# A change to a kernel

A Trainium2 kernel in Tile. Each change is traced through the code before it is run; then its result is given, and at the end why.

## The inputs

From the reference program:

~~~python
D_MODEL = 1024
BATCH = 1
SEQ = 256
DEPTH = 2
N_HEADS = 16
HEAD_DIM = D_MODEL // N_HEADS
D_FF = 4 * D_MODEL
N_MIXERS = 2
N_A_LAYERS = (DEPTH + 1) // 2
N_B_LAYERS = DEPTH // 2
NUM_BUCKETS = 32
MAX_DISTANCE = 128
MOBA_BLOCK = 256
MOBA_TOPK = 3
MOBA_Q_CHUNK = 64
DSA_Q_LORA = 256
DSA_KV_LORA = 256
IDX_HEADS = 8
IDX_DIM = 64
DSA_TOPK_MAX = 256
DSA_Q_CHUNK = 128
DSA_IN_DIM = DSA_Q_LORA + DSA_KV_LORA + IDX_DIM + IDX_HEADS
EPS = 1e-6
NEG = -1e30
kernel_name = "hybrid_moba_dsa_decoder"
_drawn_inputs = setup_inputs
def setup_inputs(seed: int = 0) -> dict:
    key = jax.random.key(seed)
    ks = jax.random.split(key, 20)
    D, H, Dh = D_MODEL, N_HEADS, HEAD_DIM
    nrm = lambda k, shape, s: jax.random.normal(k, shape, jnp.float32) * s
    gain = lambda k, shape: 1.0 + 0.05 * jax.random.normal(k, shape, jnp.float32)
    return {
        "x": nrm(ks[0], (BATCH, SEQ, D), 1.0),
        "rel_bias": nrm(ks[1], (NUM_BUCKETS, H), 0.2),
        "ln_attn": gain(ks[2], (DEPTH, D)),
        "ln_mlp": gain(ks[3], (DEPTH, D)),
        "moba_w_qkv": nrm(ks[4], (N_A_LAYERS, D, 3 * D), D ** -0.5),
        "moba_w_o": nrm(ks[5], (N_A_LAYERS, D, D), D ** -0.5),
        "dsa_w_in": nrm(ks[6], (N_B_LAYERS, D, DSA_IN_DIM), D ** -0.5),
        "dsa_g_q": gain(ks[7], (N_B_LAYERS, DSA_Q_LORA)),
        "dsa_g_kv": gain(ks[8], (N_B_LAYERS, DSA_KV_LORA)),
        "dsa_w_uq": nrm(ks[9], (N_B_LAYERS, DSA_Q_LORA, H * Dh), DSA_Q_LORA ** -0.5),
        "dsa_w_qi": nrm(ks[10], (N_B_LAYERS, DSA_Q_LORA, IDX_HEADS * IDX_DIM), DSA_Q_LORA ** -0.5),
        "dsa_w_uk": nrm(ks[11], (N_B_LAYERS, H, Dh, DSA_KV_LORA), DSA_KV_LORA ** -0.5),
        "dsa_w_uv": nrm(ks[12], (N_B_LAYERS, H, DSA_KV_LORA, Dh), DSA_KV_LORA ** -0.5),
        "dsa_w_o": nrm(ks[13], (N_B_LAYERS, H * Dh, D), (H * Dh) ** -0.5),
        "mlp_w_up": nrm(ks[14], (DEPTH, D, D_FF), D ** -0.5),
        "mlp_w_down": nrm(ks[15], (DEPTH, D_FF, D), 0.5 * D_FF ** -0.5),
        "final_norm": gain(ks[16], (D,)),
    }
def setup_inputs(seed=0):
    import zlib
    import numpy as np
    out = dict(_drawn_inputs(seed))
    spreads = {}
    factors = {'dsa_g_kv': 3.604}
    for name, (base, spread) in spreads.items():
        noise = np.random.default_rng([zlib.crc32(name.encode()), seed]).standard_normal(out[name].shape)
        drawn = base * np.exp(spread * noise) if base else spread * noise
        out[name] = __import__('jax').numpy.asarray(drawn.astype(out[name].dtype))
    for name, factor in factors.items():
        out[name] = (out[name] * factor).astype(out[name].dtype)
    return out
~~~

## The kernel

This version passes the check below.

~~~python
import math
from contextlib import ExitStack
import numpy as np
import concourse.bass as bass
import concourse.tile as tile
from concourse import mybir
from concourse._compat import with_exitstack
import concourse._compat as _compat
def _warn_once_fixed(msg, *args, **kwargs):
    kwargs.pop("level", None)
_compat.warn_once_per_call_stack = _warn_once_fixed
_compat.log.warn_once_per_call_stack = _warn_once_fixed
try:
    import concourse.bass as _b
    _b.log.warn_once_per_call_stack = _warn_once_fixed
except Exception:
    pass
F32 = mybir.dt.float32
F32R = mybir.dt.float32r
AF = mybir.ActivationFunctionType
OP = mybir.AluOpType
PSUM = bass.MemoryType.PSUM
DRAM = bass.MemoryType.DRAM
D = 1024
S = 256
H = 16
DH = 64
FF = 4096
NB = 32
MAXD = 128
CQ = 256
CKV = 256
IH = 8
ID = 64
CIN = CQ + CKV + ID + IH
TOPK = 64
EPS = 1e-6
NEG = -1e30
TAKEN = -3e38
BW = 384
KT = D // 128
NRAW = 2
NHL = 4
@with_exitstack
def decoder_kernel(ctx: ExitStack, tc: tile.TileContext, x, rel_bias, ln_attn, ln_mlp, moba_w_qkv, moba_w_o,
                   dsa_w_in, dsa_g_q, dsa_g_kv, dsa_w_uq, dsa_w_qi, dsa_w_uk, dsa_w_uv, dsa_w_o,
                   mlp_w_up, mlp_w_down, final_norm, onehot, future, ident_in, out):
    nc = tc.nc
    sb = ctx.enter_context(tc.tile_pool(name="sb", bufs=1))
    pp = ctx.enter_context(tc.tile_pool(name="pp", bufs=1, space=PSUM))
    dd = ctx.enter_context(tc.tile_pool(name="dd", bufs=1, space=DRAM))
    def view(t, off, ap):
        return bass.AP(tensor=t.tensor, offset=t.offset + off, ap=ap)
    ctx.enter_context(tc.manual_schedule())
    ALL = slice(None)
    QUARTERS = ((0, 0), (1, 0), (0, 1), (1, 1))
    def tok(t):
        return slice(t * 128, (t + 1) * 128)
    def half(hf):
        return slice(hf * 512, (hf + 1) * 512)
    def shaped(t, shape):
        if len(shape) == 2:
            return t
        names = " ".join(f"d{i}" for i in range(len(shape) - 1))
        return t.rearrange(f"p ({names}) -> p {names}", **{f"d{i}": n for i, n in enumerate(shape[1:])})
    def split(hi, lo, src, eng=None):
        nc.scalar.activation(hi, src, AF.Copy)
        (eng or nc.vector).tensor_tensor(lo, src, hi.bitcast(F32), op=OP.subtract)
    class Chunk:
        def __init__(self, shape, src, parts=4, whole=False, eng=None):
            self.shape, self.src, self.parts, self.whole, self.eng = shape, src, parts, whole, eng
            self.done = False
        def load(self, pieces=None):
            n = math.prod(self.shape[1:])
            self.raw = shaped(sb.tile([128, n], F32, name="raw", tag="raw", bufs=NRAW, padded_shape=[128, 2048]),
                              self.shape)
            n = self.shape[1] // len(self.src)
            for i, s in enumerate(self.src):
                nc.sync.dma_start(self.raw[:, i * n:(i + 1) * n], s)
        def pieces(self):
            if self.whole:
                return [lambda: None]
            n = math.prod(self.shape[1:])
            self.hl = tuple(shaped(sb.tile([128, n], F32R, name=nm, tag=nm, bufs=NHL, padded_shape=[128, 2048]),
                                   self.shape) for nm in ("wh", "wl"))
            n, m = self.shape[1], self.shape[2]
            if n % self.parts == 0:
                n //= self.parts
                cuts = [(ALL, slice(i * n, (i + 1) * n)) for i in range(self.parts)]
            else:
                k = self.parts // n
                cuts = [(ALL, i, slice(j * (m // k), (j + 1) * (m // k))) for i in range(n) for j in range(k)]
            return [lambda c=c: split(self.hl[0][c], self.hl[1][c], self.raw[c], self.eng) for c in cuts]
    chunks = []
    loaded, opened = [0], [0]
    pending = []
    def load_to(n):
        while loaded[0] < min(n, len(chunks)):
            chunks[loaded[0]].load()
            loaded[0] += 1
    def feed(n):
        for _ in range(n):
            if pending:
                pending.pop(0)[1]()
    def open_to(n):
        while opened[0] < min(n, len(chunks)):
            i = opened[0]
            if i >= NHL and not chunks[i - NHL].done:
                return
            ps = chunks[i].pieces()
            for k, p in enumerate(ps):
                last = k == len(ps) - 1 and not chunks[i].whole
                pending.append((i, lambda p=p, last=last, i=i: (p(), load_to(i + 1 + NRAW) if last else None)))
            opened[0] += 1
    def use(i, lazy=False):
        open_to(i + NHL)
        while pending and (not lazy or pending[0][0] <= i):
            feed(1)
        assert opened[0] > i
        return chunks[i].hl
    def finish(*ids):
        for i in ids:
            chunks[i].done = True
    def add(*a, **k):
        chunks.append(Chunk(*a, **k))
        return len(chunks) - 1
    def rows(w, r0, n=2, width=D, pitch=D, c0=0):
        return view(w, r0 * pitch + c0, [[pitch, 128], [128 * pitch, n], [1, width]])
    cV = [add([128, 2, D], [rows(moba_w_qkv, c * 256 + 128 * i, 1, D, 3 * D, 2 * D) for i in range(2)])
          for c in range(4)]
    cQK = [add([128, 2 * KT, 128], [rows(moba_w_qkv, 0, KT, 128, 3 * D, n * D + j * 128) for n in range(2)])
           for j in range(8)]
    cO0 = [add([128, 2, D], [rows(moba_w_o, c * 256)]) for c in range(4)]
    NU = FF // 256
    UK_STEP = 8
    def add_mlp(l):
        up, dn, uk = [], [], None
        for c in range(NU):
            up.append(add([128, KT, 256], [rows(mlp_w_up, l * D, KT, 256, FF, c * 256)]))
            if c > 1:
                dn.append(add([128, 2, D], [rows(mlp_w_down, l * FF + (c - 2) * 256)]))
            if l == 0 and c == UK_STEP:
                uk = add([128, 8, 256], [rows(dsa_w_uk, 0, 8, 256, 256)], whole=True)
        for c in (NU - 2, NU - 1):
            dn.append(add([128, 2, D], [rows(mlp_w_down, l * FF + c * 256)]))
        return up, dn, uk
    cUp0, cDn0, cUk = add_mlp(0)
    cInQ = add([128, KT, CQ], [rows(dsa_w_in, 0, KT, CQ, CIN, 0)])
    cIdx = add([128, KT, ID + IH], [rows(dsa_w_in, 0, KT, ID + IH, CIN, CQ + CKV)], parts=2)
    cQi = add([128, 2, IH * ID], [rows(dsa_w_qi, 0, 2, 512, 512)], parts=2)
    cInKV = add([128, KT, CKV], [rows(dsa_w_in, 0, KT, CKV, CIN, CQ)])
    cUv = add([128, 2, D], [view(dsa_w_uv, ck * 128 * DH, [[DH, 128], [CKV * DH, H], [1, DH]]) for ck in range(2)])
    cUq = add([128, 2, D], [rows(dsa_w_uq, 0)], eng=nc.gpsimd)
    cO1 = [add([128, 2, D], [rows(dsa_w_o, c * 256)]) for c in range(4)]
    cUp1, cDn1, _ = add_mlp(1)
    cFn = add([128, 1, D], [view(final_norm, 0, [[0, 128], [D, 1], [1, D]])], whole=True)
    X = [sb.tile([128, D], F32, name=f"x{t}") for t in range(2)]
    for hf in range(2):
        nc.sync.dma_start(X[0][:, half(hf)], view(x, hf * 512, [[D, 128], [1, 512]]))
    ident = sb.tile([128, 128], F32, name="ident")
    nc.scalar.dma_start(ident, ident_in)
    grow = sb.tile([16, 128], F32, name="grow")
    nc.scalar.dma_start(grow, view(ln_attn, 0, [[128, 16], [1, 128]]))
    load_to(1)
    nc.sync.dma_start(X[1], view(x, 128 * D, [[D, 128], [1, D]]))
    load_to(NRAW)
    grow2 = sb.tile([20, 128], F32, name="grow2")
    nc.scalar.dma_start(grow2[0:16], view(ln_mlp, 0, [[128, 16], [1, 128]]))
    nc.scalar.dma_start(grow2[16:18], view(dsa_g_q, 0, [[128, 2], [1, 128]]))
    nc.scalar.dma_start(grow2[18:20], view(dsa_g_kv, 0, [[128, 2], [1, 128]]))
    table = sb.tile([NB, H], F32, name="table")
    nc.scalar.dma_start(table, rel_bias)
    hot = sb.tile([NB, BW], F32, name="hot", tag="pa", bufs=2)
    nc.scalar.dma_start(hot, onehot)
    fut = sb.tile([H, BW], F32, name="fut", tag="pb", bufs=2)
    nc.scalar.dma_start(fut, future)
    half_neg = sb.tile([128, 1], F32, name="half_neg")
    nc.vector.memset(half_neg, -0.5)
    def mm3(out_ap, a, b, first, last):
        (ah, al), (bh, bl) = a, b
        nc.tensor.matmul(out_ap, ah, bh, start=first, stop=False)
        nc.tensor.matmul(out_ap, ah, bl, start=False, stop=False)
        nc.tensor.matmul(out_ap, al, bh, start=False, stop=last)
    def pair(t, *idx):
        return tuple(p[idx] for p in t)
    turn = [0]
    def psum(name, tag=None):
        if tag is None:
            tag = f"p{turn[0] % 4}"
            turn[0] += 1
        return pp.tile([128, 512], F32, name=name, tag=tag, bufs=4 if tag == "acc" else 1)
    gT = sb.tile([128, 36], F32, name="gT")
    xT = (sb.tile([128, KT, S], F32R, name="xTh"), sb.tile([128, KT, S], F32R, name="xTl"))
    va = (sb.tile([128, 2, D], F32R, name="vah"), sb.tile([128, 2, D], F32R, name="val"))
    vb = tuple(p.rearrange("p k s -> p (k s)").rearrange("p (a b) -> p a b", a=2) for p in xT)
    RS = [sb.tile([128, 2, S], F32, name=f"RS{i}") for i in range(2)]
    bias = sb.tile([128, H, 256], F32, name="bias")
    def sq_mean(src, n, col):
        junk = sb.tile([128, 512], F32, name="junk")
        nc.scalar.activation(junk[:, :src.shape[-1]], src, AF.Square, scale=n ** -0.5, accum_out=col)
    def rstd_of(cols, name):
        acc = cols[0]
        for i, c in enumerate(cols):
            nxt = sb.tile([128, 1], F32, name="ms", tag="ms", bufs=4)
            if i == 0:
                nc.vector.tensor_scalar(nxt, c, EPS, None, op0=OP.add)
            else:
                nc.vector.tensor_tensor(nxt, acc, c, op=OP.add)
            acc = nxt
        r = sb.tile([128, 1], F32, name=name, tag="rstd", bufs=8)
        nc.gpsimd.tensor_tensor(r, acc, half_neg, op=OP.pow)
        return r
    def gained(dst, src_ps, g):
        nc.scalar.activation(dst[0], src_ps, AF.Copy, scale=g)
        nc.vector.scalar_tensor_tensor(dst[1], src_ps, g, dst[0].bitcast(F32), op0=OP.mult, op1=OP.subtract)
    def turn_x(t, hf, gcol):
        ps = psum("xt_ps")
        for i in range(4):
            nc.tensor.transpose(ps[:, tok(i)], X[t][:, tok(4 * hf + i)], ident)
        for i in range(4):
            k = 4 * hf + i
            gained(pair(xT, ALL, k, tok(t)), ps[:, tok(i)], gT[:, gcol + k:gcol + k + 1])
    class Sums:
        def __init__(self):
            self.t = [sb.tile([128, 4], F32, name="ss", tag="ss", bufs=4) for _ in range(2)]
            self.n = [0, 0]
        def add(self, t, src):
            sq_mean(src, D, self.t[t][:, self.n[t]:self.n[t] + 1])
            self.n[t] += 1
        def rstd(self, t):
            return rstd_of([self.t[t][:, i:i + 1] for i in range(self.n[t])], "rx")
    def row_spread(dst, rs, scale=1.0):
        ps = psum("rs_ps")
        for t in range(2):
            nc.tensor.transpose(ps[:, tok(t)], rs[t][:, 0:1].to_broadcast([128, 128]), ident)
        nc.vector.tensor_scalar(dst, ps[:, :S], scale, None, op0=OP.mult)
    def v_store(v, t, hf, ps, r):
        nc.scalar.activation(v[0][:, t, half(hf)], ps, AF.Copy, scale=r)
        nc.vector.scalar_tensor_tensor(v[1][:, t, half(hf)], ps, r, v[0][:, t, half(hf)].bitcast(F32),
                                       op0=OP.mult, op1=OP.subtract)
    def qk_scale(ps, rs2):
        f = sb.tile([128, 2, S], F32, name="qk", tag="fA", bufs=2)
        nc.vector.tensor_tensor(f, ps.rearrange("p (a s) -> p a s", a=2), rs2, op=OP.mult)
        return f
    def qk_split(f, eng=None):
        t = (sb.tile([128, 2, S], F32R, name="qkh", tag="fB", bufs=3),
             sb.tile([128, 2, S], F32R, name="qkl", tag="fC", bufs=3))
        split(*t, f, eng)
        return t
    CS = (slice(0, 128), slice(128, 384))
    class Head:
        def __init__(self, h, mask=None):
            self.h, self.mask = h, mask
            self.rows = slice(h % 2 * 64, h % 2 * 64 + 64)
            self.b = (bias[:, h, 128:256], bias[:, h, 0:256])
        def masked(self):
            bm = sb.tile([128, BW], F32, name="bm", tag="bm", bufs=2)
            for t, c in enumerate(CS):
                nc.gpsimd.tensor_tensor(bm[:, c], self.b[t], self.mask[:, c], op=OP.add)
            self.b = (bm[:, CS[0]], bm[:, CS[1]])
        def logits(self, qk):
            r = self.rows
            lg = psum("lg", "p0")
            mm3(lg[:, 0:128], pair(qk, r, 0, tok(0)), pair(qk, r, 1, tok(0)), True, True)
            mm3(lg[:, 128:384], pair(qk, r, 0, tok(1)), pair(qk, r, 1), True, True)
            sneg = sb.tile([128, BW], F32, name="sneg", tag="pa", bufs=2)
            nmax = sb.tile([128, 2], F32, name="nmax", tag="nmax", bufs=4)
            self.sums = sb.tile([128, 2], F32, name="sums", tag="sums", bufs=4)
            self.p = sb.tile([128, BW], F32, name="p", tag="pb", bufs=2)
            for t, c in enumerate(CS):
                nc.vector.tensor_tensor_reduce(out=sneg[:, c], in0=lg[:, c], in1=self.b[t], scale=-1.0, scalar=3e38,
                                               op0=OP.add, op1=OP.min, accum_out=nmax[:, t:t + 1])
                nc.scalar.activation(self.p[:, c], sneg[:, c], AF.Exp, bias=nmax[:, t:t + 1], scale=-1.0,
                                     accum_out=self.sums[:, t:t + 1])
        def norm(self):
            rinv = sb.tile([128, 2], F32, name="rinv", tag="rinv", bufs=4)
            nc.vector.reciprocal(rinv, self.sums)
            self.pn = sb.tile([128, BW], F32, name="pn", tag="pc", bufs=2)
            for t, c in enumerate(CS):
                nc.gpsimd.tensor_scalar(self.pn[:, c], self.p[:, c], rinv[:, t:t + 1], None, op0=OP.mult)
        def turn(self):
            pt = psum("pt", "p1")
            for i in range(3):
                nc.tensor.transpose(pt[:, tok(i)], self.pn[:, tok(i)], ident)
            self.pT = (sb.tile([128, BW], F32R, name="pth", tag="pd", bufs=2),
                       sb.tile([128, BW], F32R, name="ptl", tag="pe", bufs=2))
            split(*self.pT, pt[:, :BW])
        def values(self, v, oT):
            h, r = self.h, self.rows
            po = psum("po", "p2")
            c = slice(h * 64, (h + 1) * 64)
            mm3(po[:64, 0:256], pair(v, ALL, 0, c), pair(self.pT, ALL, slice(0, 256)), True, False)
            mm3(po[:64, 128:256], pair(v, ALL, 1, c), pair(self.pT, ALL, slice(256, 384)), False, True)
            oh, ol = oT[h // 4]
            split(oh[r, h // 2 % 2], ol[r, h // 2 % 2], po[:64, 0:256])
    def new_oT():
        return [(sb.tile([128, 2, S], F32R, name="oh", tag="bh", bufs=4),
                 sb.tile([128, 2, S], F32R, name="ol", tag="bl", bufs=4)) for _ in range(4)]
    def row_unit(acc, lhs, w, i, t, c, first, last):
        hf = c.start // 512
        mm3(acc[t][hf][:, c.start - hf * 512:c.stop - hf * 512], pair(lhs, ALL, i, tok(t)), pair(w, ALL, i, c),
            first, last)
    def new_acc(name):
        return [[psum(name, "acc") for _ in range(2)] for _ in range(2)]
    def add_x(acc, t, c, sums):
        hf = c.start // 512
        nc.vector.tensor_tensor(X[t][:, c], acc[t][hf][:, c.start - hf * 512:c.stop - hf * 512], X[t][:, c], op=OP.add)
    def close_out(acc, todo, sums, gcol):
        for n, (t, hf) in enumerate(QUARTERS):
            for m, (lhs, w) in enumerate(todo):
                for i in range(2):
                    row_unit(acc, lhs, w, i, t, half(hf), False, m == 1 and i == 1)
            add_x(acc, t, half(hf), sums)
            if n:
                turn_x(*QUARTERS[n - 1], gcol)
            sums.add(t, X[t][:, half(hf)])
    def mlp(cUp, cDn, gcol, sums, side=None):
        rs = RS[0]
        def up_mm(ps, w, f, ks):
            for k in ks:
                mm3(ps, pair(w, ALL, k, tok(f)), pair(xT, ALL, k), k == 0, k == KT - 1)
        def act_r(r, ps):
            nc.vector.scalar_tensor_tensor(r, ps.rearrange("p (a s) -> p a s", s=S), 0.0,
                                           rs[:, 1:2].to_broadcast([128, r.shape[1], S]), op0=OP.max, op1=OP.mult)
        def new_r():
            return sb.tile([128, 2, S], F32, name="r", tag="fA", bufs=2)
        def act(r):
            h = sb.tile([128, 2, S], F32, name="h", tag="fB", bufs=3)
            nc.gpsimd.tensor_tensor(h, r, r, op=OP.mult)
            hh = sb.tile([128, 2, S], F32R, name="hh", tag="bh", bufs=4)
            hl = sb.tile([128, 2, S], F32R, name="hl", tag="bl", bufs=4)
            nc.scalar.activation(hh, r, AF.Square)
            feed(2)
            nc.vector.tensor_tensor(hl, h, hh.bitcast(F32), op=OP.subtract)
            return hh, hl
        w = use(cUp[0])
        ps = [psum("up"), psum("up")]
        up_mm(ps[0][:, :S], w, 0, range(4))
        turn_x(1, 1, gcol)
        up_mm(ps[1][:, :S], w, 1, range(4))
        rx = [sums.rstd(t) for t in range(2)]
        up_mm(ps[0][:, :S], w, 0, range(4, 8))
        row_spread(rs[:, 1], rx)
        up_mm(ps[1][:, :S], w, 1, range(4, 8))
        finish(cUp[0])
        r = new_r()
        for f in range(2):
            act_r(r[:, f:f + 1], ps[f][:, :S])
        hT = [act(r)]
        acc = None
        for c in range(1, NU):
            w = use(cUp[c])
            ps = psum("up")
            for f in range(2):
                up_mm(ps[:, f * S:(f + 1) * S], w, f, range(KT))
            finish(cUp[c])
            r = new_r()
            act_r(r, ps)
            open_to(cUp[c] + 1 + NHL)
            hT.append(act(r))
            feed(len(pending))
            if side and c == UK_STEP:
                side(0)
            if c >= 2:
                w = use(cDn[c - 2])
                if acc is None:
                    acc = new_acc("dn")
                for i in range(2):
                    for t, hf in QUARTERS:
                        row_unit(acc, hT[c - 2], w, i, t, half(hf), c == 2 and i == 0, False)
                finish(cDn[c - 2])
                if side and c == UK_STEP:
                    side(1)
        return acc, [(hT[NU - 2], use(cDn[NU - 2])), (hT[NU - 1], use(cDn[NU - 1]))]
    gains_ps = psum("gains_ps")
    nc.tensor.transpose(gains_ps[:, :16], grow, ident[:16, :16])
    nc.vector.tensor_copy(gT[:, :16], gains_ps[:, :16])
    open_to(1)
    turn_x(0, 0, 0)
    feed(2)
    turn_x(0, 1, 0)
    feed(2)
    acc = new_acc("v")
    def v_mm(c, t, w):
        for i in range(2):
            for hf in range(2):
                mm3(acc[t][hf], pair(xT, ALL, 2 * c + i, tok(t)), pair(w, ALL, i, half(hf)),
                    c == 0 and i == 0, c == 3 and i == 1)
    w = chunks[cV[0]].hl
    v_mm(0, 0, w)
    for hf in range(2):
        turn_x(1, hf, 0)
    v_mm(0, 1, w)
    finish(cV[0])
    open_to(2)
    feed(4)
    brow_ps = psum("brow_ps")
    nc.tensor.matmul(brow_ps[:H, :BW], table, hot, start=True, stop=True)
    brow = sb.tile([H, BW], F32, name="brow", tag="pb", bufs=2)
    nc.vector.tensor_tensor(brow, brow_ps[:H, :BW], fut, op=OP.add)
    gains_ps = psum("gains_ps")
    nc.tensor.transpose(gains_ps[:, 16:36], grow2, ident[:20, :20])
    nc.vector.tensor_copy(gT[:, 16:36], gains_ps[:, 16:36])
    skew = dd.tile([H, 128, BW], F32, name="skew")
    def skew_out(g):
        nc.sync.dma_start(view(skew, 4 * g * 128 * BW, [[128 * BW, 4], [BW, 128], [1, BW]]),
                          brow[4 * g:4 * g + 4, None, :].to_broadcast([4, 128, BW]))
    def skew_in(g):
        nc.sync.dma_start(bias[:, 4 * g:4 * g + 4],
                          view(skew, 127 + 4 * g * 128 * BW, [[BW - 1, 128], [128 * BW, 4], [1, 256]]))
    skew_out(0)
    sums = Sums()
    for c in range(1, 4):
        open_to(cV[c] + 2)
        feed(len(pending))
        w = chunks[cV[c]].hl
        for t in range(2):
            v_mm(c, t, w)
        finish(cV[c])
        if c == 1:
            skew_in(0)
            skew_out(1)
            for t in range(2):
                for hf in range(2):
                    sums.add(t, X[t][:, half(hf)])
            rx = [sums.rstd(t) for t in range(2)]
        if c == 2:
            skew_in(1)
            row_spread(RS[1][:, 1], rx)
            nc.vector.tensor_scalar(RS[1][:, 0], RS[1][:, 1], DH ** -0.5, None, op0=OP.mult)
    for t in range(2):
        for hf in range(2):
            v_store(va, t, hf, acc[t][hf], rx[t])
    open_to(cQK[0] + 3)
    oT = new_oT()
    qk, todo_split = {}, []
    def proj_units(j):
        state = {}
        def unit(n, hf):
            def go():
                w = use(cQK[j], lazy=True)
                if not state:
                    state["ps"] = psum("qk_ps", "p3" if j == 0 else "acc")
                for k in range(4 * hf, 4 * hf + 4):
                    mm3(state["ps"][:, n * 256:(n + 1) * 256], pair(w, ALL, n * KT + k), pair(xT, ALL, k),
                        k == 0, k == KT - 1)
                if n == 1 and hf == 1:
                    finish(cQK[j])
                    f = qk_scale(state["ps"], RS[1])
                    todo_split.append(lambda: qk.__setitem__(j, qk_split(f)))
            return go
        return [unit(n, hf) for n in range(2) for hf in range(2)]
    def o_units(c, ci, held):
        def unit(i, t, hf):
            def go():
                w = use(ci, lazy=True)
                if not held:
                    held.append(new_acc("o"))
                row_unit(held[0], oT[c], w, i, t, half(hf), c == 0 and i == 0, False)
                if i == 1 and (t, hf) == QUARTERS[-1]:
                    finish(ci)
            return go
        return [unit(i, t, hf) for i in range(2) for t, hf in QUARTERS]
    def both(us):
        return [lambda a=us[i], b=us[i + 1]: (a(), b()) for i in range(0, len(us), 2)]
    def run(units, n):
        for _ in range(n):
            if units:
                units.pop(0)()
    def splits():
        while todo_split:
            todo_split.pop(0)()
    units = []
    for j in range(8):
        units += proj_units(j)
    held = []
    for c in range(2):
        units += both(o_units(c, cO0[c], held))
    heads = [Head(h) for h in range(H)]
    run(units, 5)
    splits()
    run(units, 1)
    for i in range(H + 2):
        if i < H:
            heads[i].logits(qk[i // 2])
        splits()
        run(units, 1)
        if i < H:
            heads[i].norm()
        feed(1)
        if i >= 2:
            heads[i - 2].values(va, oT)
        run(units, 1)
        feed(1)
        if 0 < i <= H:
            heads[i - 1].turn()
        if i in (1, 3):
            skew_out((i + 3) // 2)
        if i in (2, 4):
            skew_in((i + 2) // 2)
    run(units, len(units))
    sums = Sums()
    close_out(held[0], [(oT[2], use(cO0[2])), (oT[3], use(cO0[3]))], sums, 16)
    finish(*cO0)
    def wuk_turn(ck):
        if ck == 0:
            use_raw(cUk)
        for q in range(2):
            tp = psum("wuk_ps")
            for i in range(4):
                nc.tensor.transpose(tp[:, tok(i)], chunks[cUk].raw[:, 4 * q + i, tok(ck)], ident)
            split(va[0][:, ck, half(q)], va[1][:, ck, half(q)], tp)
        if ck == 1:
            finish(cUk)
            load_to(cUk + 1 + NRAW)
    def use_raw(i):
        open_to(i + 1)
        while pending and pending[0][0] <= i:
            feed(1)
        assert opened[0] > i
    acc, todo = mlp(cUp0, cDn0, 16, sums, wuk_turn)
    sums = Sums()
    close_out(acc, todo, sums, 8)
    finish(cDn0[-2], cDn0[-1])
    w = use(cInQ)
    cps = [psum("cq_ps", "acc") for _ in range(2)]
    def in_mm(ps, w, t, hf):
        for k in range(4 * hf, 4 * hf + 4):
            mm3(ps[:, :256], pair(xT, ALL, k, tok(t)), pair(w, ALL, k), k == 0, k == KT - 1)
    cT = [(sb.tile([128, 2, S], F32R, name=f"c{n}h"), sb.tile([128, 2, S], F32R, name=f"c{n}l")) for n in range(2)]
    rc = [[None, None], [None, None]]
    def c_store(n, t, ps):
        c = sb.tile([128, 256], F32, name="c", tag="fA", bufs=2, padded_shape=[128, 512])
        nc.scalar.activation(c, ps[:, :256], AF.Copy, scale=rx[t])
        return c
    def c_turn(n, t, c):
        tp = psum("ct_ps")
        for i in range(2):
            nc.tensor.transpose(tp[:, tok(i)], c[:, tok(i)], ident)
        for i in range(2):
            gained(pair(cT[n], ALL, i, tok(t)), tp[:, tok(i)], gT[:, 32 + 2 * n + i:33 + 2 * n + i])
    def c_norm(n, t, c):
        col = sb.tile([128, 1], F32, name="ssc", tag="ssc", bufs=4)
        sq_mean(c, CQ, col)
        rc[n][t] = rstd_of([col], "rc")
    in_mm(cps[0], w, 0, 0)
    turn_x(1, 1, 8)
    in_mm(cps[1], w, 1, 0)
    rx = [sums.rstd(t) for t in range(2)]
    in_mm(cps[0], w, 0, 1)
    c0 = c_store(0, 0, cps[0])
    row_spread(RS[0][:, 1], rx)
    in_mm(cps[1], w, 1, 1)
    finish(cInQ)
    c1 = c_store(0, 1, cps[1])
    c_turn(0, 0, c0)
    wi = use(cIdx)
    ips = psum("i_ps", "acc")
    def idx_mm(ks):
        for k in ks:
            mm3(ips[:ID + IH, :S], pair(wi, ALL, k), pair(xT, ALL, k), k == 0, k == KT - 1)
    idx_mm(range(4))
    c_turn(0, 1, c1)
    c_norm(0, 0, c0)
    c_norm(0, 1, c1)
    idx_mm(range(4, 8))
    finish(cIdx)
    wqi = use(cQi)
    wkv = use(cInKV)
    kx = sb.tile([128, S], F32, name="kx", tag="pc", bufs=2, padded_shape=[128, BW])
    kxh = sb.tile([128, S], F32R, name="kxh")
    kxl = sb.tile([128, S], F32R, name="kxl")
    nc.vector.tensor_tensor(kx[:ID + IH], ips[:ID + IH, :S], RS[0][:ID + IH, 1], op=OP.mult)
    for b in (0, 64):
        split(kxh[b:b + 64], kxl[b:b + 64], kx[:64])
    qi = []
    for g in range(2):
        ps = psum("qi_ps", "acc")
        for f in range(2):
            for ck in range(2):
                mm3(ps[:, f * 256:(f + 1) * 256], pair(wqi, ALL, ck, tok(2 * g + f)), pair(cT[0], ALL, ck),
                    ck == 0, ck == 1)
        t = (sb.tile([128, 2, S], F32R, name="qih", tag="fB", bufs=3),
             sb.tile([128, 2, S], F32R, name="qil", tag="fC", bufs=3))
        split(*t, ps.rearrange("p (a s) -> p a s", a=2))
        qi.append(t)
    finish(cQi)
    kvps = [psum("ckv_ps", "acc") for _ in range(2)]
    tp = psum("wi_ps")
    for t in range(2):
        nc.tensor.transpose(tp[:, t * IH:(t + 1) * IH], kx[64:64 + IH, tok(t)], ident[64:64 + IH, 64:64 + IH])
    wix = sb.tile([128, 2, IH], F32, name="wix")
    for t in range(2):
        nc.vector.tensor_scalar(wix[:, t], tp[:, t * IH:(t + 1) * IH], rc[0][t], IH ** -0.5 * ID ** -0.5,
                                op0=OP.mult, op1=OP.mult)
    in_mm(kvps[0], wkv, 0, 0)
    score = sb.tile([128, BW], F32, name="score", tag="bm", bufs=2)
    nc.gpsimd.memset(score, 0.0)
    for t, c in enumerate(CS):
        nc.gpsimd.affine_select(score[:, c], score[:, c], pattern=[[-1, c.stop - c.start]], compare_op=OP.is_ge,
                                fill=NEG, base=128 * t, channel_multiplier=1)
    for h in range(IH):
        r = slice(h % 2 * 64, h % 2 * 64 + 64)
        ps = psum("sc_ps")
        for t, c in enumerate(CS):
            n = c.stop - c.start
            mm3(ps[:, c], pair(qi[h // 4], r, h // 2 % 2, tok(t)), (kxh[r, :n], kxl[r, :n]), True, True)
        rl = sb.tile([128, BW], F32, name="rl", tag="pa", bufs=2)
        nc.scalar.activation(rl, ps[:, :BW], AF.Relu)
        for t, c in enumerate(CS):
            nc.vector.scalar_tensor_tensor(score[:, c], rl[:, c], wix[:, t, h:h + 1], score[:, c],
                                           op0=OP.mult, op1=OP.add)
    work = sb.tile([128, BW], F32, name="work", tag="bm", bufs=2)
    mask = sb.tile([128, BW], F32, name="mask")
    found = [0]
    def search():
        src = work if found[0] else score
        tops = [sb.tile([128, 8], F32, name="top", tag="top", bufs=4) for _ in CS]
        for top, c in zip(tops, CS):
            nc.vector.max(out=top, in_=src[:, c])
        for top, c in zip(tops, CS):
            nc.vector.match_replace(out=work[:, c], in_to_replace=top, in_values=src[:, c], imm_value=TAKEN)
        found[0] += 1
    in_mm(kvps[0], wkv, 0, 1)
    ck0 = c_store(1, 0, kvps[0])
    search()
    search()
    in_mm(kvps[1], wkv, 1, 0)
    c_turn(1, 0, ck0)
    search()
    in_mm(kvps[1], wkv, 1, 1)
    finish(cInKV)
    ck1 = c_store(1, 1, kvps[1])
    c_norm(1, 0, ck0)
    search()
    wuv = use(cUv)
    acc = new_acc("v1")
    def v1_mm(t, hf):
        for ck in range(2):
            mm3(acc[t][hf], pair(cT[1], ALL, ck, tok(t)), pair(wuv, ALL, ck, half(hf)), ck == 0, ck == 1)
    v1_mm(0, 0)
    c_turn(1, 1, ck1)
    c_norm(1, 1, ck1)
    v1_mm(0, 1)
    search()
    v_store(vb, 0, 0, acc[0][0], rc[1][0])
    v1_mm(1, 0)
    search()
    v_store(vb, 0, 1, acc[0][1], rc[1][0])
    v1_mm(1, 1)
    finish(cUv)
    row_spread(RS[1][:, 0], rc[0], DH ** -0.5)
    row_spread(RS[1][:, 1], rc[1])
    search()
    v_store(vb, 1, 0, acc[1][0], rc[1][1])
    wuq = use(cUq, lazy=True)
    qk = {}
    def proj1(j):
        ps = psum("qk_ps", "p3")
        for n, w in ((0, wuq), (1, va)):
            for ck in range(2):
                mm3(ps[:, n * 256:(n + 1) * 256], pair(w, ALL, ck, tok(j)), pair(cT[n], ALL, ck), ck == 0, ck == 1)
        if j == 7:
            finish(cUq)
        return qk_scale(ps, RS[1])
    f = proj1(0)
    search()
    for t, c in enumerate(CS):
        nc.vector.tensor_scalar(mask[:, c], work[:, c], -2e38, NEG, op0=OP.is_gt, op1=OP.mult)
    qk[0] = qk_split(f)
    v_store(vb, 1, 1, acc[1][1], rc[1][1])
    heads = [Head(h, mask) for h in range(H)]
    heads[0].masked()
    f = proj1(1)
    qk[1] = qk_split(f)
    oT = new_oT()
    held = []
    o0, o1 = o_units(0, cO1[0], held), o_units(1, cO1[1], held)
    for i in range(H + 2):
        if i < H:
            heads[i].logits(qk[i // 2])
        f = None
        if i % 2 == 0 and i <= 10:
            f = proj1(i // 2 + 2)
        if i + 1 < H:
            heads[i + 1].masked()
        if i < H:
            heads[i].norm()
        if i >= 6:
            run(o0 if o0 else o1, 1)
        feed(1)
        if i >= 2:
            heads[i - 2].values(vb, oT)
        if f is not None:
            qk[i // 2 + 2] = qk_split(f)
        if i >= 6:
            run(o0 if o0 else (o1 if i >= 10 else []), 1)
        if 0 < i <= H:
            heads[i - 1].turn()
    run(o0, len(o0))
    run(o1, len(o1))
    sums = Sums()
    close_out(held[0], [(oT[2], use(cO1[2])), (oT[3], use(cO1[3]))], sums, 24)
    finish(*cO1)
    acc, todo = mlp(cUp1, cDn1, 24, sums)
    finish(cDn1[-2], cDn1[-1])
    use_raw(cFn)
    fn = chunks[cFn].raw
    sums = Sums()
    xf = sb.tile([128, 2, D], F32, name="xf", tag="raw", bufs=NRAW)
    for t, c in ((0, half(0)), (0, half(1)), (1, half(0)), (1, half(1))):
        for m, (lhs, w) in enumerate(todo):
            for i in range(2):
                row_unit(acc, lhs, w, i, t, c, False, m == 1 and i == 1)
        add_x(acc, t, c, sums)
        sums.add(t, X[t][:, c])
        nc.vector.tensor_tensor(xf[:, t, c], X[t][:, c], fn[:, 0, c], op=OP.mult)
        if c.stop == D:
            r = sums.rstd(t)
            y = [sb.tile([128, 512], F32, name="y", tag="fA", bufs=2) for _ in range(2)]
            nc.scalar.activation(y[0], xf[:, t, half(0)], AF.Copy, scale=r)
            nc.sync.dma_start(view(out, t * 128 * D, [[D, 128], [1, 512]]), y[0])
            nc.vector.tensor_scalar(y[1], xf[:, t, half(1)], r, None, op0=OP.mult)
            nc.sync.dma_start(view(out, t * 128 * D + 512, [[D, 128], [1, 512]]), y[1])
def _bias_constants():
    n = np.arange(256)
    nf = np.maximum(n, 1).astype(np.float32)
    large = 16 + (np.log(nf / np.float32(16)) / np.float32(math.log(MAXD / 16)) * np.float32(16)).astype(np.int32)
    bucket = np.where(n < 16, n, np.minimum(large, NB - 1))
    hot = np.zeros((NB, BW), np.float32)
    future = np.zeros((H, BW), np.float32)
    for u in range(BW):
        if u <= 255:
            hot[bucket[255 - u], u] = 1.0
        else:
            future[:, u] = NEG
    return hot, future
_INS = ["x", "rel_bias", "ln_attn", "ln_mlp", "moba_w_qkv", "moba_w_o", "dsa_w_in", "dsa_g_q", "dsa_g_kv", "dsa_w_uq",
        "dsa_w_qi", "dsa_w_uk", "dsa_w_uv", "dsa_w_o", "mlp_w_up", "mlp_w_down", "final_norm"]
def kernel(**inputs):
    import concourse.bacc as _bacc
    from concourse.bass_utils import run_bass_kernel_spmd as _run
    nc = _bacc.Bacc("TRN2", target_bir_lowering=False, num_devices=1)
    arrays, args = {}, []
    hot, future = _bias_constants()
    consts = {"onehot": hot, "future": future, "ident": np.eye(128, dtype=np.float32)}
    for name in _INS + list(consts):
        a = np.ascontiguousarray(inputs[name] if name in inputs else consts[name])
        arrays[f"in_{name}"] = a
        args.append(nc.dram_tensor(f"in_{name}", a.shape, mybir.dt.from_np(a.dtype), kind="ExternalInput").ap())
    out = nc.dram_tensor("out", (1, S, D), F32, kind="ExternalOutput").ap()
    with tile.TileContext(nc) as tc:
        decoder_kernel(tc, *args, out)
    r = _run(nc, [arrays], core_ids=[0])
    return r.results[0]["out"]
~~~

## The check

Each version is built for the chip and then run in the instruction-level simulator with its race detector on. The run must end, and the outputs must be finite and agree with the reference within bounds. A version can fail by a data race, a semaphore race, a deadlock, NaN or inf, wrong values, a read of memory that it has not written, or a refusal by the build. The simulator fills memory that was never written with NaN and refuses most reads of bytes that still belong to an earlier tile. Tile gives a tile its slot at its first write; tiles of one tag take their slots in the order in which the code first writes them, while other ready work may be reordered; a deadlock over slots is found when the kernel is built.

## Change 1, to the kernel above

~~~diff
--- before.py
+++ after.py
@@ -112,9 +112,9 @@
                 last = k == len(ps) - 1 and not chunks[i].whole
                 pending.append((i, lambda p=p, last=last, i=i: (p(), load_to(i + 1 + NRAW) if last else None)))
             opened[0] += 1
-    def use(i, lazy=False):
+    def use(i):
         open_to(i + NHL)
-        while pending and (not lazy or pending[0][0] <= i):
+        while pending and pending[0][0] <= i:
             feed(1)
         assert opened[0] > i
         return chunks[i].hl
@@ -149,7 +149,8 @@
     cIdx = add([128, KT, ID + IH], [rows(dsa_w_in, 0, KT, ID + IH, CIN, CQ + CKV)], parts=2)
     cQi = add([128, 2, IH * ID], [rows(dsa_w_qi, 0, 2, 512, 512)], parts=2)
     cInKV = add([128, KT, CKV], [rows(dsa_w_in, 0, KT, CKV, CIN, CQ)])
-    cUv = add([128, 2, D], [view(dsa_w_uv, ck * 128 * DH, [[DH, 128], [CKV * DH, H], [1, DH]]) for ck in range(2)])
+    cUv = add([128, 2, D], [view(dsa_w_uv, ck * 128 * DH, [[DH, 128], [CKV * DH, H], [1, DH]]) for ck in range(2)],
+              eng=nc.gpsimd)
     cUq = add([128, 2, D], [rows(dsa_w_uq, 0)], eng=nc.gpsimd)
     cO1 = [add([128, 2, D], [rows(dsa_w_o, c * 256)]) for c in range(4)]
     cUp1, cDn1, _ = add_mlp(1)
@@ -159,12 +160,12 @@
         nc.sync.dma_start(X[0][:, half(hf)], view(x, hf * 512, [[D, 128], [1, 512]]))
     ident = sb.tile([128, 128], F32, name="ident")
     nc.scalar.dma_start(ident, ident_in)
-    grow = sb.tile([16, 128], F32, name="grow")
+    grow = sb.tile([16, 128], F32, name="grow", tag="pc", bufs=2, padded_shape=[16, BW])
     nc.scalar.dma_start(grow, view(ln_attn, 0, [[128, 16], [1, 128]]))
     load_to(1)
     nc.sync.dma_start(X[1], view(x, 128 * D, [[D, 128], [1, D]]))
     load_to(NRAW)
-    grow2 = sb.tile([20, 128], F32, name="grow2")
+    grow2 = sb.tile([20, 128], F32, name="grow2", tag="pc", bufs=2, padded_shape=[20, BW])
     nc.scalar.dma_start(grow2[0:16], view(ln_mlp, 0, [[128, 16], [1, 128]]))
     nc.scalar.dma_start(grow2[16:18], view(dsa_g_q, 0, [[128, 2], [1, 128]]))
     nc.scalar.dma_start(grow2[18:20], view(dsa_g_kv, 0, [[128, 2], [1, 128]]))
@@ -196,7 +197,7 @@
     RS = [sb.tile([128, 2, S], F32, name=f"RS{i}") for i in range(2)]
     bias = sb.tile([128, H, 256], F32, name="bias")
     def sq_mean(src, n, col):
-        junk = sb.tile([128, 512], F32, name="junk")
+        junk = sb.tile([128, 512], F32, name="junk", tag="fD", bufs=2)
         nc.scalar.activation(junk[:, :src.shape[-1]], src, AF.Square, scale=n ** -0.5, accum_out=col)
     def rstd_of(cols, name):
         acc = cols[0]
@@ -211,15 +212,16 @@
         nc.gpsimd.tensor_tensor(r, acc, half_neg, op=OP.pow)
         return r
     def gained(dst, src_ps, g):
-        nc.scalar.activation(dst[0], src_ps, AF.Copy, scale=g)
-        nc.vector.scalar_tensor_tensor(dst[1], src_ps, g, dst[0].bitcast(F32), op0=OP.mult, op1=OP.subtract)
+        n = g.shape[1]
+        f = sb.tile([128, n, 128], F32, name="xg", tag="fD", bufs=2, padded_shape=[128, 4, 128])
+        nc.vector.tensor_tensor(f, src_ps.rearrange("p (a b) -> p a b", b=128), g[:, :, None].to_broadcast([128, n, 128]),
+                                op=OP.mult)
+        split(*dst, f)
     def turn_x(t, hf, gcol):
         ps = psum("xt_ps")
         for i in range(4):
             nc.tensor.transpose(ps[:, tok(i)], X[t][:, tok(4 * hf + i)], ident)
-        for i in range(4):
-            k = 4 * hf + i
-            gained(pair(xT, ALL, k, tok(t)), ps[:, tok(i)], gT[:, gcol + k:gcol + k + 1])
+        gained(pair(xT, ALL, slice(4 * hf, 4 * hf + 4), tok(t)), ps, gT[:, gcol + 4 * hf:gcol + 4 * hf + 4])
     class Sums:
         def __init__(self):
             self.t = [sb.tile([128, 4], F32, name="ss", tag="ss", bufs=4) for _ in range(2)]
@@ -306,6 +308,7 @@
         hf = c.start // 512
         nc.vector.tensor_tensor(X[t][:, c], acc[t][hf][:, c.start - hf * 512:c.stop - hf * 512], X[t][:, c], op=OP.add)
     def close_out(acc, todo, sums, gcol):
+        open_to(len(chunks))
         for n, (t, hf) in enumerate(QUARTERS):
             for m, (lhs, w) in enumerate(todo):
                 for i in range(2):
@@ -314,6 +317,7 @@
             if n:
                 turn_x(*QUARTERS[n - 1], gcol)
             sums.add(t, X[t][:, half(hf)])
+            feed(2)
     def mlp(cUp, cDn, gcol, sums, side=None):
         rs = RS[0]
         def up_mm(ps, w, f, ks):
@@ -339,6 +343,8 @@
         turn_x(1, 1, gcol)
         up_mm(ps[1][:, :S], w, 1, range(4))
         rx = [sums.rstd(t) for t in range(2)]
+        open_to(len(chunks))
+        feed(4)
         up_mm(ps[0][:, :S], w, 0, range(4, 8))
         row_spread(rs[:, 1], rx)
         up_mm(ps[1][:, :S], w, 1, range(4, 8))
@@ -350,6 +356,7 @@
         acc = None
         for c in range(1, NU):
             w = use(cUp[c])
+            feed(len(pending))
             ps = psum("up")
             for f in range(2):
                 up_mm(ps[:, f * S:(f + 1) * S], w, f, range(KT))
@@ -363,6 +370,7 @@
                 side(0)
             if c >= 2:
                 w = use(cDn[c - 2])
+                feed(len(pending))
                 if acc is None:
                     acc = new_acc("dn")
                 for i in range(2):
@@ -438,7 +446,7 @@
         state = {}
         def unit(n, hf):
             def go():
-                w = use(cQK[j], lazy=True)
+                w = use(cQK[j])
                 if not state:
                     state["ps"] = psum("qk_ps", "p3" if j == 0 else "acc")
                 for k in range(4 * hf, 4 * hf + 4):
@@ -453,7 +461,7 @@
     def o_units(c, ci, held):
         def unit(i, t, hf):
             def go():
-                w = use(ci, lazy=True)
+                w = use(ci)
                 if not held:
                     held.append(new_acc("o"))
                 row_unit(held[0], oT[c], w, i, t, half(hf), c == 0 and i == 0, False)
@@ -537,8 +545,7 @@
         tp = psum("ct_ps")
         for i in range(2):
             nc.tensor.transpose(tp[:, tok(i)], c[:, tok(i)], ident)
-        for i in range(2):
-            gained(pair(cT[n], ALL, i, tok(t)), tp[:, tok(i)], gT[:, 32 + 2 * n + i:33 + 2 * n + i])
+        gained(pair(cT[n], ALL, ALL, tok(t)), tp[:, :256], gT[:, 32 + 2 * n:34 + 2 * n])
     def c_norm(n, t, c):
         col = sb.tile([128, 1], F32, name="ssc", tag="ssc", bufs=4)
         sq_mean(c, CQ, col)
@@ -549,12 +556,16 @@
     rx = [sums.rstd(t) for t in range(2)]
     in_mm(cps[0], w, 0, 1)
     c0 = c_store(0, 0, cps[0])
+    open_to(len(chunks))
+    feed(2)
     row_spread(RS[0][:, 1], rx)
     in_mm(cps[1], w, 1, 1)
     finish(cInQ)
     c1 = c_store(0, 1, cps[1])
     c_turn(0, 0, c0)
     wi = use(cIdx)
+    open_to(len(chunks))
+    feed(2)
     ips = psum("i_ps", "acc")
     def idx_mm(ks):
         for k in ks:
@@ -563,10 +574,12 @@
     c_turn(0, 1, c1)
     c_norm(0, 0, c0)
     c_norm(0, 1, c1)
+    feed(2)
     idx_mm(range(4, 8))
     finish(cIdx)
     wqi = use(cQi)
     wkv = use(cInKV)
+    open_to(len(chunks))
     kx = sb.tile([128, S], F32, name="kx", tag="pc", bufs=2, padded_shape=[128, BW])
     kxh = sb.tile([128, S], F32R, name="kxh")
     kxl = sb.tile([128, S], F32R, name="kxl")
@@ -585,6 +598,7 @@
         split(*t, ps.rearrange("p (a s) -> p a s", a=2))
         qi.append(t)
     finish(cQi)
+    feed(4)
     kvps = [psum("ckv_ps", "acc") for _ in range(2)]
     tp = psum("wi_ps")
     for t in range(2):
@@ -625,6 +639,7 @@
     ck0 = c_store(1, 0, kvps[0])
     search()
     search()
+    feed(4)
     in_mm(kvps[1], wkv, 1, 0)
     c_turn(1, 0, ck0)
     search()
@@ -653,7 +668,7 @@
     row_spread(RS[1][:, 1], rc[1])
     search()
     v_store(vb, 1, 0, acc[1][0], rc[1][1])
-    wuq = use(cUq, lazy=True)
+    wuq = use(cUq)
     qk = {}
     def proj1(j):
         ps = psum("qk_ps", "p3")
~~~

### Trace

1. Diff, in order.
- `use` loses its `lazy` argument and now feeds only pieces with index <= i.
- `cUv` splits its low half on gpsimd.
- `grow` and `grow2` join tag `pc` (2 slots of 1536 B).
- `junk` joins new tag `fD` (2 slots of 2048 B).
- `gained` takes n columns at once: an `xg` product in `fD`, then `split`. `turn_x` calls it with n=4 and `c_turn` with n=2.
- `close_out` gains `open_to(len(chunks))` and `feed(2)` per quarter. `mlp` gains `open_to`, `feed(4)`, and `feed(len(pending))` after two `use` calls.
- The second-layer code gains several `open_to` and `feed` calls. Call sites drop `lazy=True`.

2. Can a piece run before its raw is loaded? The last piece of chunk j calls `load_to(j + 3)`, which loads j+2. `pending` is in index order, so chunk i's raw is loaded by the last piece of i-2. The whole chunk `cUk` never loads anything. Chunk cUk+1 is loaded by cUk-1 (`load_to(cUk+2)`), and cUk+2 by cUk+1. `cFn` is loaded by the last piece of cDn1[14]. No read comes early.

3. Can `open_to(len(chunks))` overwrite live `wh`/`wl` slots? It stops at `if i >= NHL and not chunks[i - NHL].done`, and, but for `finish(cDn1[-2], cDn1[-1])` at the end, `finish` follows the last reader in program order. In the first `close_out`, cO0[0] and cO0[1] are done, so cUp0[0] and cUp0[1] open. cUp0[2] is four after cO0[2], which is not done, so opening stops. Four calls of `feed(2)` run exactly the 8 pieces. Nothing live is taken.

4. `mlp` around UK_STEP, with u = cUp0[8], dn6 = u+1, uk = u+2, up9 = u+3, dn7 = u+4. `use(u)` then `feed(len(pending))` runs up9's pieces. The old `use` did the same, since it drained everything. After `finish`, `open_to(u+5)` opens dn7 and it is drained before `side(0)`, on both versions. The `done` gate caps the early open at u+3 while u is unfinished, so opening cannot run further ahead than before. The raw of `uk` is held while up9 and dn7 use the other slot in turn, and neither waits for the transposes that release it. The order here is that of the passing code, so no new cycle is formed.

5. Second `close_out` (a = cDn0[14]): cInQ = a+2 and cIdx = a+3 open, and cQi needs a. cInQ's 4 pieces have already run in `mlp`, and cIdx's 2 fit within 8. After `finish(cDn0[-2], cDn0[-1])`, cQi and cInKV open. `feed(2)` after `c0` runs cQi's two pieces. Once cInQ is finished, `use(cIdx)` opens cUv, and the next two `feed(2)` run cInKV's four. With cIdx finished, the later `open_to` opens cUq. `feed(4)` after `finish(cQi)` runs cUv, and `feed(4)` after two searches runs cUq. `use(cUv)` opens cO1[0] and cO1[1] (cQi and cInKV are done). Their 8 pieces are fed one per head; by i=6 `use(cO1[0])` finds its four already run. `assert opened[0] > i` holds at each.

6. End: `use(cDn1[14])` and `use(cDn1[15])` drain through dn15, and `cFn` is whole. `xf` takes a raw slot freed by split reads. `fn` keeps its own.

7. `gained`: `ps.rearrange("p (a b) -> p a b", b=128)` gives [128,4,128], or [128,2,128] from `tp[:, :256]`. The gain [128,n,1] broadcasts to the same shape. Column range for n=0 is 32:34 and for n=1 34:36, inside `gT` [128,36]. turn_x uses gcol+4hf to +4, matching the old k = 4*hf+i. Targets `xT[:, 4hf:4hf+4, tok(t)]` and `cT[n][:, :, tok(t)]` have equal shapes. DVE reads one PSUM tensor; the Trainium skill's PSUM page permits at most one, so the operand is legal. The hi part rounds the same fp32 product as before, so values agree. Is `g[:, :, None]` accepted? `brow[4 * g:4 * g + 4, None, :].to_broadcast` shows the idiom on a tile; a trailing None on a sliced view is a small builder uncertainty.

8. `fD` rotation: `xg` is written by DVE, read by ACT, then by DVE. `junk` is written by ACT and read by none. Each waits only on earlier readers or, behind `junk`, on the earlier write, so there is no cycle.

9. `pc`: grow takes one slot, grow2 the other, each read by a `gains_ps` transpose before any `pn`. `hot` [32,BW] in `pa` already mixes partition counts. `grow2`'s three DMAs cover rows 0 to 19, all that the transpose reads.

10. gpsimd for `cUv`: raw, `wl` and bitcast `wh` are all SBUF, so there is no PSUM access. Same form as `cUq`. Readers of `wuv` come after.

11. Space per partition, bytes.
- raw 16384, wh+wl 65536, X 8192, ident 512, table 64: 90688.
- Six tags of 3072 (pa to pe, bm): 109120. xT 16384, va 16384, RS 4096, bias 16384: 162368.
- fA 4096, fB and fC 12288, bh and bl 16384: 195136. cT 8192, kxh and kxl 2048, mask 1536: 206912.
- fD 4096: 211008. gT 144, half_neg 4, ms 16, rstd 32, ss 64, nmax, sums and rinv 96, ssc 16, top 128, wix 64: 211572.
- Rounding small tiles up to 32 B adds about 844: 212416.

The limit by the Trainium skill's SBUF page is about 208 KiB, about 212800, leaving about 400. The change adds 2048 and gives back 1024 from grow and grow2. It fits, narrowly.

12. PSUM tags and allocation order: `psum()` calls are unchanged in number and sequence, so the banks are unchanged.

13. Weighing: no fault was followed to failure. The riskiest new access is the early weight split into `wh`/`wl` slots, closed by the `chunks[i - NHL].done` gate. Remaining doubt lies in the margin of about 400 bytes and the broadcast view at build. The forecast is that the version passes.

Verdict before the run: it passes the check (chance of passing: 86 in 100).

### Result

The version passed the check.

## Why change 1 passed

A near version deadlocked:

~~~text
DeadlockException: Deadlock detected!
Tile xg_3572 (needed by I-3573, InstTensorTensor from kernel.py::217) is waiting for a slot of tag 'fA' of pool 'sb' (bufs=2); all of that tag's slots are held by c_3542, c_3567.
Tile raw_3620 (needed by I-3621, InstDMACopy from kernel.py::79) is waiting for a slot of tag 'raw' (without tag= or offset=, a tile's tag is its name) of pool 'sb' (bufs=2); all of that tag's slots are held by raw_3401, raw_3548.
If the tiles on a line above must be live at the same time, raise bufs= for their tag or give some of them another tag.
  line 767, in kernel: with tile.TileContext(nc) as tc:
~~~

From that version to this one:

~~~diff
--- before.py
+++ after.py
@@ -161,10 +161,10 @@
     ident = sb.tile([128, 128], F32, name="ident")
     nc.scalar.dma_start(ident, ident_in)
-    grow = sb.tile([16, 128], F32, name="grow")
+    grow = sb.tile([16, 128], F32, name="grow", tag="pc", bufs=2, padded_shape=[16, BW])
     nc.scalar.dma_start(grow, view(ln_attn, 0, [[128, 16], [1, 128]]))
     load_to(1)
     nc.sync.dma_start(X[1], view(x, 128 * D, [[D, 128], [1, D]]))
     load_to(NRAW)
-    grow2 = sb.tile([20, 128], F32, name="grow2")
+    grow2 = sb.tile([20, 128], F32, name="grow2", tag="pc", bufs=2, padded_shape=[20, BW])
     nc.scalar.dma_start(grow2[0:16], view(ln_mlp, 0, [[128, 16], [1, 128]]))
     nc.scalar.dma_start(grow2[16:18], view(dsa_g_q, 0, [[128, 2], [1, 128]]))
@@ -198,5 +198,5 @@
     bias = sb.tile([128, H, 256], F32, name="bias")
     def sq_mean(src, n, col):
-        junk = sb.tile([128, 512], F32, name="junk")
+        junk = sb.tile([128, 512], F32, name="junk", tag="fD", bufs=2)
         nc.scalar.activation(junk[:, :src.shape[-1]], src, AF.Square, scale=n ** -0.5, accum_out=col)
     def rstd_of(cols, name):
@@ -214,5 +214,5 @@
     def gained(dst, src_ps, g):
         n = g.shape[1]
-        f = sb.tile([128, n, 128], F32, name="xg", tag="fA", bufs=2, padded_shape=[128, 4, 128])
+        f = sb.tile([128, n, 128], F32, name="xg", tag="fD", bufs=2, padded_shape=[128, 4, 128])
         nc.vector.tensor_tensor(f, src_ps.rearrange("p (a b) -> p a b", b=128), g[:, :, None].to_broadcast([128, n, 128]),
                                 op=OP.mult)
~~~

The tightest place is `c_turn(0, 0, c0)`. `c0` and `c1` are both already written in tag `fA` (`bufs=2`). `c0`'s last reader is `sq_mean` in `c_norm(0, 0, c0)`, and `c1` is still to be read by `c_turn(0, 1, c1)` and `c_norm(0, 1, c1)`. All of these come later in the code.

`gained` now writes a temporary. In the near version it also took `tag="fA"`. The message shows this: `xg_3572`, needed by an InstTensorTensor, waits for `fA`, whose slots are held by `c_3542` and `c_3567`. These are `c0` and `c1` at that first `c_turn`; the second call comes behind it, and at each of the last two calls at least one `c` tile has already had its last reader or is not yet written. `split(*dst, f)` waits for `xg`, while the `Square` that frees `c0` stands behind it on ScalarE under `manual_schedule()`. That closes the cycle. The `raw_3620` line is likely downstream: the splits that free the raw tiles stand behind the stalled instructions.

Here the line reads `tag="fD", bufs=2`. `fD` holds only `xg`, whose two readers follow at once in `split`, and `junk`, which nothing reads. The rule, from the message and the code, is that a slot must not wait for a reader queued behind its own consumer.

The trace in hindsight. Step 8 decided it: `fD` "waits only on earlier readers", which is true but for the earlier write where `junk` held the slot. It did not notice that `c0` and `c1` fill `fA` at that point, and step 13 ranked the `wh`/`wl` gate as riskiest instead.

One false step is 5, "the later `open_to` opens cUq". `finish(cIdx)` precedes `use(cQi)`, whose `open_to(i + NHL)` already opens it (a+7 < a+8). Nothing depends on this.

The recount of step 11 agrees: 211572, plus 844, is 212416, which leaves about 400 of about 212800. Step 3's 8 pieces also hold.

The pass settles the two doubts of step 13 for the build, the space margin and the `g[:, :, None]` view. Nothing was run on a chip.

To carry over. When a helper gains a temporary tile in a shared tag, list the tiles of that tag live at every call site, and, where they hold all of that tag's slots, check that the last reader of at least one is not queued behind the temporary's own consumer.
